# RMS statistics of the ten input tiles: squares taken mostly from the resident tiles instead of second loads, with the last tile's load issued earlier

A Trainium2 kernel in raw Bass, reviewed for correctness before it was run.

## The reference

~~~python
import math
import jax
import jax.numpy as jnp
from jax import lax
import numpy as np
D_MODEL = 1024
BATCH = 1
SEQ = 1024
DEPTH = 1
GRID_W = 64
CTX_LEN = 256
HY_WIDTH = D_MODEL // 4
NA_HEAD_DIM = 64
NA_WIDTH = D_MODEL // 2
NA_HEADS = NA_WIDTH // NA_HEAD_DIM
LRU_WIDTH = D_MODEL // 4
LRU_BLOCKS = 4
MIX_WIDTH = HY_WIDTH + NA_WIDTH + LRU_WIDTH
IN_WIDTH = 3 * HY_WIDTH + 3 * NA_WIDTH + 2 * LRU_WIDTH
HY_ORDER = 2
HY_SHORT_CONV = 3
HY_BANDS = 16
HY_EMB = 2 * HY_BANDS + 1
HY_FILTER_HIDDEN = 64
HY_FAST_DECAY = 0.3
HY_SLOW_DECAY = 1.5
HY_DECAY_TARGET = 1e-2
NA_WIN_ROWS = 8
NA_WIN_COLS = 16
NA_COL_BLOCK = 16
NA_KEY_COLS = 32
LRU_CONV = 4
LRU_C = 8.0
D_FF = -(-8 * D_MODEL // (3 * 256)) * 256
RMS_EPS = 1e-6
NEG_INF = -1e30
kernel_name = 'hybrid_hyena_natten_rglru_diffusion_block'
def rmsnorm(x, g):
    xf = x.astype(jnp.float32)
    y = xf * lax.rsqrt(jnp.mean(xf * xf, axis=-1, keepdims=True) + RMS_EPS)
    return (y * g.astype(jnp.float32)).astype(x.dtype)
def modulation(cond, w, b):
    m = jax.nn.silu(cond) @ w + b
    return jnp.split(m, 6, axis=-1)
def conv_centred(x, w, b):
    K = w.shape[0]
    L = x.shape[1]
    pl = K // 2
    pr = K - 1 - pl
    xp = jnp.pad(x, ((0, 0), (pl, pr), (0, 0)))
    y = b
    for k in range(K):
        y = y + w[k] * xp[:, k:k + L]
    return y
def hyena_filters(L, f_w1, f_b1, f_w2, f_b2, f_w3, f_freq):
    t = jnp.arange(L, dtype=jnp.float32) / L
    bands = jnp.arange(1, HY_BANDS + 1, dtype=jnp.float32)
    ang = 2.0 * math.pi * t[:, None] * bands[None, :]
    z = jnp.concatenate([t[:, None], jnp.cos(ang), jnp.sin(ang)], axis=-1)
    h = jnp.sin(f_freq[0] * (z @ f_w1 + f_b1))
    h = jnp.sin(f_freq[1] * (h @ f_w2 + f_b2))
    k = (h @ f_w3).astype(jnp.float32).reshape(L, HY_ORDER, 2, HY_WIDTH)
    deltas = jnp.abs(jnp.linspace(math.log(HY_DECAY_TARGET) / HY_FAST_DECAY,
                                  math.log(HY_DECAY_TARGET) / HY_SLOW_DECAY,
                                  HY_WIDTH, dtype=jnp.float32))
    k = k * jnp.exp(-t[:, None, None, None] * deltas)
    kf = k[:, :, 0]
    kb = k[:, :, 1]
    k_circ = jnp.concatenate([kf, jnp.zeros_like(kf[:1]), kb[:0:-1]], axis=0)
    k_circ = k_circ / jnp.sum(jnp.abs(k_circ), axis=0, keepdims=True)
    return jnp.fft.rfft(k_circ, axis=0)
def fft_conv(u, k_f):
    L = u.shape[1]
    U = jnp.fft.rfft(u, n=2 * L, axis=1)
    return jnp.fft.irfft(U * k_f[None], n=2 * L, axis=1)[:, :L]
def hyena_mixer(p, conv_w, conv_b, filt, hy_bias):
    L = p.shape[1]
    u = conv_centred(p, conv_w, conv_b).astype(jnp.float32)
    v, x1, x2 = jnp.split(u, 3, axis=-1)
    k_f = hyena_filters(L, *filt)
    z = v
    for n, gate in enumerate((x1, x2)):
        z = gate * (fft_conv(z, k_f[:, n]) + hy_bias[n].astype(jnp.float32) * z)
    return z
def na_static(grid_w):
    n_cb = grid_w // NA_COL_BLOCK
    qc = np.arange(grid_w).reshape(n_cb, NA_COL_BLOCK)
    kc0 = np.clip(np.arange(n_cb) * NA_COL_BLOCK - NA_WIN_COLS // 2, 0, grid_w - NA_KEY_COLS)
    kc = kc0[:, None] + np.arange(NA_KEY_COLS)[None, :]
    start = np.clip(qc - NA_WIN_COLS // 2, 0, grid_w - NA_WIN_COLS)
    valid = (kc[:, None, :] >= start[:, :, None]) & (kc[:, None, :] < start[:, :, None] + NA_WIN_COLS)
    dc = np.clip(kc[:, None, :] - qc[:, :, None], -(NA_WIN_COLS - 1), NA_WIN_COLS - 1) + NA_WIN_COLS - 1
    return kc, valid, dc
def na_latent(q, k, v, k_ctx, v_ctx, rpb, rows):
    B, L, H, dh = q.shape
    kr = min(NA_WIN_ROWS, rows)
    kc, valid, dc = na_static(GRID_W)
    n_cb = kc.shape[0]
    n_loc = kr * NA_KEY_COLS
    scale = dh ** -0.5
    valid = jnp.asarray(valid)[:, :, None, :]
    qg = q.reshape(B, rows, n_cb, NA_COL_BLOCK, H, dh).transpose(1, 0, 4, 2, 3, 5)
    kg = k.reshape(B, rows, GRID_W, H, dh).transpose(0, 3, 1, 2, 4)
    vg = v.reshape(B, rows, GRID_W, H, dh).transpose(0, 3, 1, 2, 4)
    kcx = k_ctx.transpose(0, 2, 1, 3)
    vcx = v_ctx.transpose(0, 2, 1, 3)
    def row_step(args):
        q_r, r = args
        rs = jnp.clip(r - kr // 2, 0, rows - kr)
        k_blk = lax.dynamic_slice_in_dim(kg, rs, kr, axis=2)[:, :, :, kc]
        v_blk = lax.dynamic_slice_in_dim(vg, rs, kr, axis=2)[:, :, :, kc]
        s_loc = jnp.einsum('bhnqd,bhrnkd->bhnqrk', q_r, k_blk).astype(jnp.float32) * scale
        dr = rs + jnp.arange(kr) - r + NA_WIN_ROWS - 1
        bias = rpb[:, dr][:, :, dc].transpose(0, 2, 3, 1, 4)
        s_loc = jnp.where(valid, s_loc + bias[None].astype(jnp.float32), NEG_INF)
        s_ctx = jnp.einsum('bhnqd,bhcd->bhnqc', q_r, kcx).astype(jnp.float32) * scale
        s = jnp.concatenate([s_loc.reshape(B, H, n_cb, NA_COL_BLOCK, n_loc), s_ctx], axis=-1)
        p = jax.nn.softmax(s, axis=-1)
        p_loc = p[..., :n_loc].reshape(B, H, n_cb, NA_COL_BLOCK, kr, NA_KEY_COLS).astype(v.dtype)
        p_ctx = p[..., n_loc:].astype(v.dtype)
        return (jnp.einsum('bhnqrk,bhrnkd->bhnqd', p_loc, v_blk)
                + jnp.einsum('bhnqc,bhcd->bhnqd', p_ctx, vcx))
    o = lax.map(row_step, (qg, jnp.arange(rows)))
    return o.transpose(1, 0, 3, 4, 2, 5).reshape(B, L, H * dh)
def attn_ctx(q, k, v):
    B, Lc, H, dh = q.shape
    s = jnp.einsum('bqhd,bkhd->bhqk', q, k).astype(jnp.float32) * (dh ** -0.5)
    p = jax.nn.softmax(s, axis=-1).astype(v.dtype)
    return jnp.einsum('bhqk,bkhd->bqhd', p, v).reshape(B, Lc, H * dh)
def linear_scan(a, b, h0, reverse):
    idx = -1 if reverse else 0
    b = b.at[:, idx].add(a[:, idx] * h0)
    def combine(e1, e2):
        a1, b1 = e1
        a2, b2 = e2
        return a1 * a2, a2 * b1 + b2
    _, h = lax.associative_scan(combine, (a, b), reverse=reverse, axis=1)
    return h
def rglru_coeffs(u, wa, ba, wi, bi, lam):
    B, L, C = u.shape
    ub = u.reshape(B, L, LRU_BLOCKS, C // LRU_BLOCKS)
    r = jax.nn.sigmoid(jnp.einsum('blnc,ncd->blnd', ub, wa.astype(jnp.float32)).reshape(B, L, C) + ba)
    i = jax.nn.sigmoid(jnp.einsum('blnc,ncd->blnd', ub, wi.astype(jnp.float32)).reshape(B, L, C) + bi)
    log_a = -LRU_C * r * jax.nn.softplus(-lam.astype(jnp.float32))
    a = jnp.exp(log_a)
    b = jnp.sqrt(-jnp.expm1(2.0 * log_a)) * (i * u)
    return a, b
def lru_mixer(p, pc, conv_w, conv_b, wa, ba, wi, bi, lam, with_ctx_out):
    xr, xg = jnp.split(p, 2, axis=-1)
    xr_c, xg_c = jnp.split(pc, 2, axis=-1)
    u = conv_centred(xr, conv_w, conv_b).astype(jnp.float32)
    u_c = conv_centred(xr_c, conv_w, conv_b).astype(jnp.float32)
    h_lat = 0.0
    h_ctx = 0.0
    for d, rev in enumerate((False, True)):
        a_c, b_c = rglru_coeffs(u_c, wa[d], ba[d], wi[d], bi[d], lam[d])
        hc = linear_scan(a_c, b_c, jnp.zeros_like(b_c[:, 0]), rev)
        h_end = hc[:, 0] if rev else hc[:, -1]
        a_l, b_l = rglru_coeffs(u, wa[d], ba[d], wi[d], bi[d], lam[d])
        h_lat = h_lat + linear_scan(a_l, b_l, h_end, rev)
        h_ctx = h_ctx + hc
    y = (h_lat * jax.nn.gelu(xg.astype(jnp.float32))).astype(p.dtype)
    if not with_ctx_out:
        return y, None
    yc = (h_ctx * jax.nn.gelu(xg_c.astype(jnp.float32))).astype(p.dtype)
    return y, yc
def mixer(h, hc, rows, with_ctx_out, w_in, w_out, hy_conv_w, hy_conv_b, hy_filt, hy_bias, na_rpb, lru_params):
    B, L, _ = h.shape
    Lc = hc.shape[1]
    s1 = 3 * HY_WIDTH
    s2 = s1 + 3 * NA_WIDTH
    p = h @ w_in
    pc = hc @ w_in
    y_hy = hyena_mixer(p[..., :s1], hy_conv_w, hy_conv_b, hy_filt, hy_bias).astype(h.dtype)
    qkv = p[..., s1:s2].reshape(B, L, 3, NA_HEADS, NA_HEAD_DIM)
    qkv_c = pc[..., s1:s2].reshape(B, Lc, 3, NA_HEADS, NA_HEAD_DIM)
    y_na = na_latent(qkv[:, :, 0], qkv[:, :, 1], qkv[:, :, 2], qkv_c[:, :, 1], qkv_c[:, :, 2], na_rpb, rows)
    y_lru, yc_lru = lru_mixer(p[..., s2:], pc[..., s2:], *lru_params, with_ctx_out)
    y = jnp.concatenate([y_hy, y_na, y_lru], axis=-1) @ w_out
    if not with_ctx_out:
        return y, None
    yc_hy = hyena_mixer(pc[..., :s1], hy_conv_w, hy_conv_b, hy_filt, hy_bias).astype(hc.dtype)
    yc_na = attn_ctx(qkv_c[:, :, 0], qkv_c[:, :, 1], qkv_c[:, :, 2])
    yc = jnp.concatenate([yc_hy, yc_na, yc_lru], axis=-1) @ w_out
    return y, yc
def swiglu(h, w_gu, w_down):
    g, u = jnp.split(h @ w_gu, 2, axis=-1)
    return (jax.nn.silu(g) * u) @ w_down
def setup_inputs(seed: int = 0) -> dict:
    key = jax.random.key(seed)
    ks = jax.random.split(key, 32)
    f32 = jnp.float32
    D = D_MODEL
    blk = LRU_WIDTH // LRU_BLOCKS
    def nrm(i, shape, scale):
        return scale * jax.random.normal(ks[i], shape, f32)
    a8 = jax.random.uniform(ks[28], (DEPTH, 2, LRU_WIDTH), f32, 0.9, 0.999)
    a_base = a8 ** (1.0 / LRU_C)
    lru_lam = jnp.log(a_base) - jnp.log1p(-a_base)
    return {
        'x': nrm(0, (BATCH, SEQ, D), 1.0),
        'c': nrm(1, (BATCH, D), 1.0),
        'ctx': nrm(2, (BATCH, CTX_LEN, D), 1.0),
        'c_ctx': nrm(3, (D,), 1.0),
        'ada_w': nrm(4, (DEPTH, D, 6 * D), D ** -0.5),
        'ada_b': nrm(5, (DEPTH, 6 * D), 0.02),
        'g_mix_pre': 1.0 + nrm(6, (DEPTH, D), 0.02),
        'g_mix_post': 1.0 + nrm(7, (DEPTH, D), 0.02),
        'g_ffn_pre': 1.0 + nrm(8, (DEPTH, D), 0.02),
        'g_ffn_post': 1.0 + nrm(9, (DEPTH, D), 0.02),
        'w_in': nrm(10, (DEPTH, D, IN_WIDTH), D ** -0.5),
        'w_out': nrm(11, (DEPTH, MIX_WIDTH, D), MIX_WIDTH ** -0.5),
        'hy_conv_w': nrm(12, (DEPTH, HY_SHORT_CONV, 3 * HY_WIDTH), HY_SHORT_CONV ** -0.5),
        'hy_conv_b': nrm(13, (DEPTH, 3 * HY_WIDTH), 0.02),
        'hy_f_w1': nrm(14, (DEPTH, HY_EMB, HY_FILTER_HIDDEN), HY_EMB ** -0.5),
        'hy_f_b1': nrm(15, (DEPTH, HY_FILTER_HIDDEN), 0.02),
        'hy_f_w2': nrm(16, (DEPTH, HY_FILTER_HIDDEN, HY_FILTER_HIDDEN), HY_FILTER_HIDDEN ** -0.5),
        'hy_f_b2': nrm(17, (DEPTH, HY_FILTER_HIDDEN), 0.02),
        'hy_f_w3': nrm(18, (DEPTH, HY_FILTER_HIDDEN, HY_ORDER * 2 * HY_WIDTH), HY_FILTER_HIDDEN ** -0.5),
        'hy_f_freq': 1.0 + nrm(19, (DEPTH, 2, HY_FILTER_HIDDEN), 0.1),
        'hy_bias': nrm(20, (DEPTH, HY_ORDER, HY_WIDTH), 1.0),
        'na_rpb': nrm(21, (DEPTH, NA_HEADS, 2 * NA_WIN_ROWS - 1, 2 * NA_WIN_COLS - 1), 0.02),
        'lru_conv_w': nrm(22, (DEPTH, LRU_CONV, LRU_WIDTH), LRU_CONV ** -0.5),
        'lru_conv_b': nrm(23, (DEPTH, LRU_WIDTH), 0.02),
        'lru_wa': nrm(24, (DEPTH, 2, LRU_BLOCKS, blk, blk), blk ** -0.5),
        'lru_ba': nrm(25, (DEPTH, 2, LRU_WIDTH), 0.02),
        'lru_wi': nrm(26, (DEPTH, 2, LRU_BLOCKS, blk, blk), blk ** -0.5),
        'lru_bi': nrm(27, (DEPTH, 2, LRU_WIDTH), 0.02),
        'lru_lam': lru_lam,
        'ffn_w_gu': nrm(29, (DEPTH, D, 2 * D_FF), D ** -0.5),
        'ffn_w_down': nrm(30, (DEPTH, D_FF, D), D_FF ** -0.5),
    }
def reference(x, c, ctx, c_ctx, ada_w, ada_b, g_mix_pre, g_mix_post, g_ffn_pre, g_ffn_post,
              w_in, w_out, hy_conv_w, hy_conv_b, hy_f_w1, hy_f_b1, hy_f_w2, hy_f_b2, hy_f_w3,
              hy_f_freq, hy_bias, na_rpb, lru_conv_w, lru_conv_b, lru_wa, lru_ba, lru_wi, lru_bi,
              lru_lam, ffn_w_gu, ffn_w_down):
    rows = x.shape[1] // GRID_W
    xc = ctx
    for l in range(DEPTH):
        with_ctx_out = l < DEPTH - 1
        sh_m, sc_m, gt_m, sh_f, sc_f, gt_f = [t[:, None, :] for t in modulation(c, ada_w[l], ada_b[l])]
        csh_m, csc_m, cgt_m, csh_f, csc_f, cgt_f = modulation(c_ctx, ada_w[l], ada_b[l])
        h = rmsnorm(x, g_mix_pre[l]) * (1.0 + sc_m) + sh_m
        hc = rmsnorm(xc, g_mix_pre[l]) * (1.0 + csc_m) + csh_m
        hy_filt = (hy_f_w1[l], hy_f_b1[l], hy_f_w2[l], hy_f_b2[l], hy_f_w3[l], hy_f_freq[l])
        lru_params = (lru_conv_w[l], lru_conv_b[l], lru_wa[l], lru_ba[l], lru_wi[l], lru_bi[l], lru_lam[l])
        y, yc = mixer(h, hc, rows, with_ctx_out, w_in[l], w_out[l], hy_conv_w[l], hy_conv_b[l],
                      hy_filt, hy_bias[l], na_rpb[l], lru_params)
        x = x + gt_m * rmsnorm(y, g_mix_post[l])
        h = rmsnorm(x, g_ffn_pre[l]) * (1.0 + sc_f) + sh_f
        x = x + gt_f * rmsnorm(swiglu(h, ffn_w_gu[l], ffn_w_down[l]), g_ffn_post[l])
        if with_ctx_out:
            xc = xc + cgt_m * rmsnorm(yc, g_mix_post[l])
            hc = rmsnorm(xc, g_ffn_pre[l]) * (1.0 + csc_f) + csh_f
            xc = xc + cgt_f * rmsnorm(swiglu(hc, ffn_w_gu[l], ffn_w_down[l]), g_ffn_post[l])
    return x
_drawn_inputs = setup_inputs
def setup_inputs(seed=0):
    import zlib
    import numpy as np
    out = dict(_drawn_inputs(seed))
    spreads = {}
    factors = {'g_mix_pre': 4.864,
     'g_mix_post': 5.205,
     'g_ffn_pre': 15.207,
     'g_ffn_post': 62.247,
     'hy_conv_b': 8.0,
     'hy_f_b1': 8.0,
     'hy_f_b2': 8.0,
     'hy_f_freq': 8.0,
     'na_rpb': 200.0,
     'lru_conv_b': 2.729,
     'lru_ba': 64.0,
     'lru_bi': 64.0}
    for name, (base, spread) in spreads.items():
        noise = np.random.default_rng([zlib.crc32(name.encode()), seed]).standard_normal(out[name].shape)
        drawn = base * np.exp(spread * noise) if base else spread * noise
        out[name] = jnp.asarray(drawn.astype(out[name].dtype))
    for name, factor in factors.items():
        out[name] = (out[name] * factor).astype(out[name].dtype)
    return out
~~~

## The kernel before

This version passed the check below.

Parts that the change does not touch are left out, as marked.

~~~python
import math
from contextlib import ExitStack
import numpy as np
import concourse.bass as bass
from concourse import mybir
F32 = mybir.dt.float32
F32R = mybir.dt.float32r
ALU = mybir.AluOpType
ACT = mybir.ActivationFunctionType
AX = mybir.AxisListType.X
ds = bass.ds
P = 128
D = 1024
SEQ = 1024
CTX = 256
KT = D // P
HALF = 512
GRID_W = 64
ROWS = SEQ // GRID_W
HY = D // 4
HEADS = 8
DH = 64
WIN_R, WIN_C = 8, 16
FF = 2816
FT = FF // P
ALL = CTX + SEQ
NEG = -1e30
EPS = 1e-6
MAGIC = 12582912.0
TWO_PI_HEAD = 6.28125
TWO_PI_REST = 2.0 * math.pi - TWO_PI_HEAD
J_OUT, J_PRE = 0, 16
E_OUT = 0
RAD = 8
TAPS = ((0, 0), (1, 2), (1, 0), (1, 3), (1, 1), (0, 3), (0, 1), (0, 2))
TILE = tuple(4 * par + i for par, i in TAPS)
DVE_SPLIT = (2, 4, 6)
PART = (1, 0, 1, 0, 1, 0, 0, 1)
TURNS = ((0, 2), (2, 6), (6, 10))
PLUS, MINUS = (0, 7, 1, 6), (4, 3, 5, 2)
J_DN = J_PRE + FT
J_D2 = J_DN + FT
NP = 5
M_LAST = (2, 3, 0, 1, 4, 5, 6, 7)
FEATS = (18, 19, 20, 21) + tuple(range(6)) + tuple(range(10, 18)) + tuple(range(6, 10))
THIRDS = ((0, 448), (448, 896), (896, ALL))
HALVES = ((CTX, CTX + HALF), (CTX + HALF, ALL))
def lat_jobs():
    out = [(fi, *THIRDS[c]) for c in range(3) for fi in range(2)]
    for fi in range(2, len(FEATS)):
        out += [(fi, a, z) for a, z in (THIRDS if 10 <= fi < 18 else HALVES)]
    return out
JOBS = lat_jobs()
FIRST = [min(j for j, job in enumerate(JOBS) if job[0] == fi) for fi in range(len(FEATS))]
LAST = [max(j for j, job in enumerate(JOBS) if job[0] == fi) for fi in range(len(FEATS))]
GATES_AFTER = {7: 0, 8: 1, 11: 2, 13: 3}
PAIRS = ((0, 4), (2, 6), (1, 5), (3, 7))
FORWARD_AT = {23: (0, 0), 24: (0, 1), 38: (1, 0), 39: (1, 1)}
INVERSE_AT = {35: (0, 0), 36: (0, 1), 50: (1, 0), 51: (1, 1)}
TURN_AT = {22: (0, 1), 25: (2, 3), 41: (4, 5)}
ACT_ONLY = 20
RSQ2 = math.sqrt(0.5)
def host_tables():
    t = np.arange(SEQ)
    g = np.arange(P)
    ktab = np.zeros((P, 4, 2, 2, 4, P))
    for m in range(4):
        f, sign = (256 * (m // 2) + g, 1.0) if m % 2 == 0 else (256 * (m // 2) + 255 - g, -1.0)
        for par in range(2):
            for i in range(4):
                th = np.pi * (((256 * i + 2 * g + par)[:, None] * (2 * f + 1)[None, :]) % 4096) / 2048
                ktab[:, m, 0, par, i], ktab[:, m, 1, par, i] = np.cos(th), -sign * np.sin(th)
    selc = np.zeros((P, 2))
    for r in range(4):
        selc[32 * r, 0], selc[32 * r + 1, 1] = 1.0, 1.0
    a = np.arange(P)
    th = np.stack([np.pi * (((8 * a[:, None] + b) * (2 * a[None, :] + 1)) % 4096) / 2048 for b in range(RAD)])
    ftab = np.stack([np.cos(th), -np.sin(th)], 2)
    order = [b for pair in PAIRS for b in pair]
    itab = ftab.transpose(3, 0, 2, 1)[:, order]
    ftab = ftab.transpose(1, 0, 2, 3)[:, order]
    tt = t.astype(np.float32) / np.float32(SEQ)
# ... lines 83 to 100 left out
    return {
        "ktab": np.ascontiguousarray(ktab.reshape(P, 8 * SEQ).astype(np.float32)),
        "selc": np.ascontiguousarray(selc.astype(np.float32)),
        "ftab": np.ascontiguousarray(ftab.reshape(P, RAD * 2 * P).astype(np.float32)),
        "itab": np.ascontiguousarray(itab.reshape(P, RAD * 2 * P).astype(np.float32)), "zfeat": np.ascontiguousarray(z),
        "decay": np.ascontiguousarray(decay.reshape(4, P, 2, HY).transpose(1, 2, 0, 3).reshape(P, KT, HY)),
        "mask": np.ascontiguousarray(mask.astype(np.float32)), "ident": np.eye(P, dtype=np.float32),
        "ones": np.ones((P, P), np.float32),
    }
KROWS = 12
KIND_COLS = ((0, 24), (8, 32), (40, 24))
BLOCK_COLS = (0, 8, 24, 40)
TABLES = ((0, 1, False), (0, 0, True), (0, 2, True), (1, 0, False), (1, 2, False), (1, 1, True))
T_AT = (544, 0, 928, 1472, 2400, 1760)
T_ZERO = (288, 1216, 2144)
T_COLS = 2688
BIAS_R, BIAS_C = 23, 47
# ... lines 118 to 123 left out
BLOCKS_Q = blocks()
EARLY = (0, 1, 6, 7, 2, 3, 4)
RESTS_DVE = (12,)
VALUES_ACT = (6, 8, 10, 12, 14, 16)
VALUES_DVE = tuple(g for g in range(18) if g not in VALUES_ACT)
LAST_USE = [max(i for i, b in enumerate(BLOCKS_Q) if b[2] == kind) for kind in range(6)]
def program(nc, A, out):
    ctx = ExitStack()
    with ctx:
# ... lines 133 to 135 left out
        def sem(name):
            return ctx.enter_context(nc.semaphore(name))
        P_HY, P_Q, P_KV, P_XG, H_, S_, SM = 24576, 49152, 65536, 116736, 124928, 157696, 206848
        arena = nc.alloc_sbuf_tensor("arena", [P, 212832 // 4], F32)
# ... lines 140 to 150 left out
        xm = at("xm", H_ + 40960, [KT, ALL])
        eo = at("eo", P_HY, [RAD, 2, 2 * HY])
        eo_lo = at("eo_lo", P_HY, [RAD, 2, 2 * HY], F32R)
        eo_hi = at("eo_hi", 57344, [RAD, 2, 2 * HY], F32R)
        kev = at("kev", 106496, [2, 2, 2 * HY])
        ktmp = at("ktmp", 122880, [2 * HY])
# ... lines 157 to 179 left out
        late_tiles = [at("late0", H_ + 30720, [2, ALL]), at("late1", H_ + 71680, [2, ALL])]
        def xin_all(n):
            return late_tiles[n - 8][:, :, 6 * P:10 * P] if n >= 8 else xin[n % 6][:].rearrange("p (a c) -> p a c", a=2)
        def xin_cols(n, k):
            return xin_all(n)[:, k // 4, (k % 4) * P:(k % 4 + 1) * P]
        xstat = [at(f"xstat{r}", a, [D]) for r, a in enumerate((S_ + 32768, S_ + 36864, H_ + 12288))]
        xres = at("xres", S_ + 32768, [2, D])
        V_ = P_KV + 20480
# ... lines 188 to 195 left out
        XR_ = P_KV + 40960
        fx = at("fx", P_HY, [90, HY])
        tabs = at("tabs", XR_ + 2048, [4, 2, P])
        kf0 = [at("kf0", V_, [6, 2, HY]), at("kf0b", XR_ + 6144, [2, 2, HY])]
        kf1 = at("kf1", P_Q, [RAD, 2, HY])
        mix_hy = at("mix_hy", P_HY, [2, SEQ])
        kh = [at("kh0", 0, [ALL], F32R), at("kh1", H_, [ALL], F32R)]
# ... lines 203 to 240 left out
        T_OFF = (40960, 57344, 73728, 24576, 90112)
# ... lines 242 to 285 left out
        dsh = small("dsh", [4])
        ssq = small("ssq", [10])
        rx = small("rx", [10])
        ninv = small("ninv", [4])
# ... lines 290 to 296 left out
        ps = ctx.enter_context(nc.psum_tensor("ps", [P, 8, 512], F32))
# ... lines 298 to 305 left out
        spec = nc.dram_tensor("spec", (2, RAD, P, 2, HY), F32, kind="Internal").ap()
# ... lines 307 to 314 left out
        par_ld, flt_ld, dec_ld = sem("par_ld"), sem("flt_ld"), sem("dec_ld")
        x_ld = [sem(f"x_ld{r}") for r in range(6)]
        xs_ld = [sem(f"xs_ld{r}") for r in range(3)]
        dchain = sem("dchain")
        achain = sem("achain")
        cols_ps, cols_ok = sem("cols_ps"), sem("cols_ok")
        silt_ok, sil_ok, silp_ok = sem("silt_ok"), sem("sil_ok"), sem("silp_ok")
        f_ps, f_arg, f_sin = sem("f_ps"), sem("f_arg"), sem("f_sin")
        k_ps, k_abs, k_eo, k_fix, kc_ok = [sem(n) for n in ("k_ps", "k_abs", "k_eo", "k_fix", "kc_ok")]
        amix_ok = sem("amix_ok")
        x_sq, x_rs, x_sqrt, x_n, x_tp, x_mod, x_hi, x_lo = [sem("x_" + n) for n in ("sq", "rs", "sqrt", "n", "tp", "mod", "hi", "lo")]
        lw_ld, l_conv, l_gp, l_gate, l_dve, l_act, l_done, lam_a, lam_d = [
            sem(n) for n in ("lw_ld", "l_conv", "l_gp", "l_gate", "l_dve", "l_act", "l_done", "lam_a", "lam_d")]
# ... lines 328 to 332 left out
        rpad = nc.dram_tensor("rpad", (HEADS, BIAS_R, BIAS_C), F32, kind="Internal").ap()
        rskew = nc.dram_tensor("rskew", (HEADS, 16, BIAS_R, 32), F32, kind="Internal").ap()
# ... lines 335 to 342 left out
        a0_ld, A0_LD0 = kraw_ld, 64
        a1_ld, A1_LD0 = x_ld[2:], 16
        p1_out, P1_OUT0 = ks_out, 256
        cg_out, CG_OUT0 = ada_ld, 256
# ... lines 347 to 349 left out
        u_ok, U_OK0 = kv_ok, 8
        t_sum, T_SUM0 = k_eo, 16
        th_ok, TH_OK0 = x_hi, 24
        tl_ok, TL_OK0 = x_mod, 24
# ... lines 354 to 369 left out
        p1_d = nc.dram_tensor("p1_d", (FT, P, HALF), F32, kind="Internal").ap()
        cg_d = nc.dram_tensor("cg_d", (FT, P, HALF), F32, kind="Internal").ap()
        act_d = nc.dram_tensor("act_d", (2, FT, P, HALF), F32, kind="Internal").ap()
        x1_d = nc.dram_tensor("x1_d", (P, KT * HALF), F32, kind="Internal").ap()
        late_ld = [sem("late_ld0"), sem("late_ld1")]
        o_tp, o_ev, st_out = sem("o_tp"), sem("o_ev"), [sem("st_out0"), sem("st_out1")]
        block = ctx.enter_context(nc.Block())
# ... lines 377 to 383 left out
        V_ROWS = {}
# ... lines 385 to 395 left out
        TILES = [(c_tok, t) for t in range(2)] + [(x_tok, t) for t in range(KT)]
        HS = [slice(0, HALF), slice(HALF, SEQ)]
# ... lines 398 to 430 left out
        def mixed_channels(c):
            return (mix_hy[:, c, :].rearrange("p (a b) -> p b a", b=RAD),
                    ps[:, 4 + 2 * c:6 + 2 * c, :].rearrange("p x (b a) -> p (x b) a", a=P))
        def z_view(ap, q):
# ... lines 435 to 444 left out
        def _(sp):
# ... lines 446 to 456 left out
            for name in ("hy_conv_w", "hy_conv_b", "lru_conv_w", "lru_conv_b", "lru_ba", "lru_bi", "lru_lam"):
                src = A[name][0].rearrange("r n -> (r n)") if len(A[name].shape) == 3 else A[name][0]
                src = r8(src)
                sp.dma_start(rowsB[off:off + src.shape[0], :], src).then_inc(par_ld, 16)
# ... lines 461 to 466 left out
                sp.dma_start(raw[:, b, 0:nk * P].rearrange("p (k n) -> p k n", n=P), src).then_inc(raw_ld[b], 16)
            def phase(J0, pairs, src, begin=1):
                with sp.Fori(begin, pairs) as i:
                    for b in range(2):
                        raw_dma(b, i * 2 + (J0 + b), src(i, b))
            def pair0(J0, src):
                for b in range(2):
                    raw_dma(b, J0 + b, src(0, b), first=J0 == 0)
            src_o = lambda i, b: w_out[:, :, ds((i * 2 + b) * P, P)]
            src_d = lambda j: w_dn[:, j % 3 * KT:min(j % 3 * KT + KT, FT), j // 3 * P:(j // 3 + 1) * P]
            def ada_dma(dst, q, n, src, landed):
                if n is not None:
                    sp.wait_ge(mod_rd, n)
                sp.dma_start(dst[:, q, :].rearrange("p (k n) -> p k n", n=P), src).then_inc(landed[q], 16)
            def lat_raw(fi):
                if fi >= 2:
                    sp.wait_ge(llo, fi - 1)
                f = FEATS[fi]
                sp.dma_start(raw[:, fi % 2, :].rearrange("p (k n) -> p k n", n=P), w_in[:, :, f * P:(f + 1) * P]).then_inc(lraw_ld[fi % 2], 16)
            sp.dma_start(hrow[0:1, :], A["hy_bias"].rearrange("a o c -> a (o c)")).then_inc(par_ld, 16)
            def k_raw(n):
                if n >= 2:
                    sp.wait_ge(klo, n - 1)
                sp.dma_start(raw[:, n % 2, :], A["ktab"][:, (n - n % 2 + PART[n]) * SEQ:(n - n % 2 + PART[n] + 1) * SEQ]).then_inc(kraw_ld[n % 2], 16)
            sp.wait_ge(rz_ok, 1)
            sp.dma_start(rpad.rearrange("h r c -> h (r c)"), zpad[0:HEADS, :]).then_inc(rz_ld, 16)
            k_raw(0)
            k_raw(1)
            for q in range(4):
                sp.dma_start(ada0[q][:], ada[:, :, q * HALF:(q + 1) * HALF]).then_inc(mix_ld[q], 16)
            def x_dma(n):
                src, t = TILES[n]
                landed = late_ld[n - 8] if n >= 8 else x_ld[n % 6]
                sp.dma_start(xin_all(n), src[t * P:(t + 1) * P, :].rearrange("p (a c) -> p a c", a=2)).then_inc(landed, 16)
            def spectrum_store(n):
                m, ri = n // 2, PART[n]
                sp.wait_ge(kv_ok, n + 1)
                for side, j in enumerate((PLUS[m], MINUS[m])):
                    for o in range(2):
                        sp.dma_start(spec[o, j, :, ri, :], kev[:, n % 2, side, o * HY:(o + 1) * HY]).then_inc(ks_out[n % 2], 16)
            k_raw(2)
            sp.wait_ge(ada_mm, 1)
            for n in range(4):
                x_dma(n)
            sp.wait_ge(ada_mm, 2)
            x_dma(4)
            x_dma(5)
            k_raw(3)
            spectrum_store(0)
            sp.wait_ge(ada_mm, 4)
            x_dma(8)
            k_raw(4)
            sp.wait_ge(x_sq, 10)
            x_dma(9)
            spectrum_store(1)
            k_raw(5)
            spectrum_store(2)
            k_raw(6)
            spectrum_store(3)
            k_raw(7)
            sp.wait_ge(x_tp, KT)
            x_dma(6)
            x_dma(7)
            spectrum_store(4)
            sp.wait_ge(klo, 7)
            lat_raw(0)
            spectrum_store(5)
            sp.wait_ge(klo, 8)
            lat_raw(1)
            spectrum_store(6)
            spectrum_store(7)
            for r in range(2):
                sp.wait_ge(ks_out[r], 256)
            for g, name in enumerate(("lru_wa", "lru_wi")):
                for d in range(2):
                    for c in range(2):
                        for e in range(2):
                            sp.dma_start(l_w[64 * e:64 * e + 64, g * 4 + d * 2 + c, :], A[name][0, d, 2 * c + e]).then_inc(lw_ld, 16)
            for fi in range(2, 4):
                lat_raw(fi)
            sp.wait_ge(rz_ld, 16)
            sp.dma_start(rpad[:, 4:19, 8:39], A["na_rpb"][0]).then_inc(rp_ld, 16)
            sp.wait_ge(rp_ld, 16)
            for c in range(16):
                sp.dma_start(rskew[:, c], rpad[:, :, 15 - c:47 - c]).then_inc(rs_ld, 16)
            for fi in range(4, 10):
                lat_raw(fi)
            sp.wait_ge(l_conv, 2)
            def fft_tables(n):
                o, part = n // 4, n % 4
                src = A["ftab" if part < 2 else "itab"]
                sp.dma_start(tabs[:].rearrange("p b r n -> p (b r n)"), src[:, (part % 2) * 8 * P:(part % 2 + 1) * 8 * P]).then_inc(tab_ld, 16)
            def fft_filter(o):
                for j in range(RAD):
                    dst = kf1[:, j] if o else kf0[0][:, j] if j < 6 else kf0[1][:, j - 6]
                    sp.dma_start(dst, spec[o, j]).then_inc(kspec_ld[o], 16)
            lat_raw(10)
            lat_raw(11)
            sp.wait_ge(l_done, 4)
            fft_tables(0)
            fft_filter(0)
            for j in range(FIRST[10], len(JOBS)):
                fi = JOBS[j][0]
                if j == FIRST[fi] and fi + 2 < len(FEATS):
                    lat_raw(fi + 2)
                if j in FORWARD_AT:
# ... lines 573 to 587 left out
            sp.wait_ge(rs_ld, 256)
            sp.wait_ge(ljob, len(JOBS))
            sp.dma_start(mask[:], A["mask"]).then_inc(mask_ld, 16)
            bias_dma(0)
# ... lines 592 to 685 left out
                if u:
                    act_store(u - 1, 1)
                if u in (2, 3):
                    act0_dma(u - 2)
                if u == FT - 1:
                    act0_dma(2)
                act_store(u, 0)
            act_store(FT - 1, 1)
            act1_dma(0)
            act1_dma(1)
            sp.wait_ge(x1_out, X1_OUT0 + 16)
            for i in range(FT):
                if i + 2 < FT:
                    rows_dma(i + 2)
                    if i + 3 < FT:
                        act0_dma(i + 3)
                    act1_dma(i + 2)
                else:
                    raw_dma(i % 2, J_DN + i + 2, src_d(i + 2 - FT))
                if i in (4, 6, 8, 10):
                    c = (i - 4) * KT * HALF // 8
                    sp.dma_start(x1h[0][:].rearrange("p k n -> p (k n)")[:, c:c + KT * HALF // 4],
                                 x1_d[:, c:c + KT * HALF // 4]).then_inc(x1_ld, 16)
            def outputs(q):
                sp.wait_ge(o_ev, q + 1)
                sp.dma_start(out[0, q * P:(q + 1) * P, :], xres[:, q % 2, :]).then_inc(st_out[q % 2], 16)
            for j in range(2, 24):
                raw_dma(j % 2, J_D2 + j, src_d(j), FT - 2 * KT if j % 3 == 2 else KT)
                if j in (11, 14, 17, 20):
                    outputs((j - 11) // 3)
            for q in range(4):
                sp.wait_ge(o_ev, 5 + q)
                sp.dma_start(out[0, (4 + q) * P:(5 + q) * P, :], ost[:, q, :]).then_inc(st_out[q % 2], 16)
            for b in range(2):
                sp.wait_ge(st_out[b], 64)
        @block.scalar
        def _(act):
            def split(J, half, b):
                act.wait_ge(raw_ld[b], half * 16 + 16)
                if not isinstance(J, int) or J >= 2:
                    act.wait_ge(job_done, J - 1)
                act.activation(w_hi[:, b, :], raw[:, b, :], ACT.Copy).then_inc(hi_done, 1)
            def stats_dma(n):
                src, t = TILES[n]
                act.dma_start(xstat[n % 3][:], src[t * P:(t + 1) * P, :]).then_inc(xs_ld[n % 3], 16)
            def mean_square(n):
                if n:
                    act.wait_ge(x_sq, n)
                act.wait_ge(xs_ld[n % 3], 16 * (n // 3 + 1))
                act.activation(xstat[n % 3][:], xstat[n % 3][:], ACT.Square, accum_out=ssq[:, n:n + 1]).then_inc(x_sq, 1)
                if n + 3 < len(TILES):
                    act.wait_ge(x_sq, n + 1)
                    stats_dma(n + 3)
            act.dma_start(zf[0:33, :], A["zfeat"]).then_inc(flt_ld, 16)
            act.dma_start(w12[0:33, 0, :], A["hy_f_w1"][0]).then_inc(flt_ld, 16)
            for j in range(2):
                act.dma_start(w12[64 * j:64 * j + 64, 1, :], A["hy_f_w2"][0]).then_inc(id_ld, 16)
            for j in range(2):
                act.dma_start(w3s[64 * j:64 * j + 64].rearrange("p o x c -> p (o x c)"), A["hy_f_w3"][0]).then_inc(dec_ld, 16)
            act.dma_start(dec[:], A["decay"]).then_inc(dec_ld, 16)
            stats_dma(0)
            stats_dma(1)
            for layer, dst in ((0, h1), (1, h2f)):
                act.wait_ge(f_arg, layer + 1)
                act.activation(dst[:], farg[:], ACT.Sin).then_inc(f_sin, 1)
                if layer == 0:
                    act.wait_ge(k_e, 1)
                    stats_dma(2)
            act.wait_ge(cols_ok, 1)
            act.activation(sil_t[:], colA[:, 0:16], ACT.Tanh, scale=0.5).then_inc(silt_ok, 1)
            act.wait_ge(lam_d, 1)
            act.activation(lam[:, 1, :], lam[:, 0, :], ACT.Exp, scale=-1.0).then_inc(lam_a, 1)
            def k_head(n):
                act.wait_ge(kraw_ld[n % 2], 16 * (n // 2 + 1))
                if n >= 2:
                    act.wait_ge(kjob, n - 1)
                act.activation(w_hi[:, n % 2, :], raw[:, n % 2, :], ACT.Copy).then_inc(khi, 1)
            k_head(0)
            mean_square(0)
            mean_square(1)
            def filter_head(k):
                act.activation(eo_hi[:, k].rearrange("p x c -> p (x c)"), eo[:, k].rearrange("p x c -> p (x c)"), ACT.Copy).then_inc(e_hi, 1)
            for t in range(RAD):
                if t:
                    act.wait_ge(k_eo, 4 * (t // 2) + 3 + t % 2)
                else:
                    act.wait_ge(k_fix, 1)
                if t >= 2:
                    act.wait_ge(k_max, t - 1)
                act.activation(kabs[t % 2][:], eo[:, TILE[t]], ACT.Abs).then_inc(k_abs, 1)
                filter_head(TILE[t])
            k_head(1)
            mean_square(2)
            mean_square(3)
            def mod_rows(ch):
                act.wait_ge(ada_mm, ch + 1)
                if ch == 0:
                    act.wait_ge(rz_ld, 16)
                if ch >= 2:
                    act.wait_ge(mod_done, 2 + 4 * (ch - 1))
                act.activation(arow[:, ch % 2, :], ps[:, 6 - 2 * (ch % 2), :], ACT.Copy).then_inc(arow_ok, 1)
            def head_of(J):
                split(J, J // 2, J % 2)
            def normalise(n):
                if n >= 8:
                    act.wait_ge(late_ld[n - 8], 16)
                else:
                    act.wait_ge(x_ld[n % 6], 16 * (n // 6 + 1))
                act.activation(xin_all(n), xin_all(n), ACT.Copy, scale=rx[:, n:n + 1]).then_inc(x_n, 1)
            def input_heads(G, half):
                a, z = TURNS[G]
                for k in range(4 * half, 4 * half + 4):
                    act.wait_ge(x_mod, KT * G + k + 1)
                    act.activation(ha_hi[:, k, a * P:z * P], xm[:, k, a * P:z * P], ACT.Copy).then_inc(x_hi, 1)
            def spectrum_copy(n):
                act.wait_ge(kjob, n + 1)
                if n:
                    act.wait_ge(kv_rd, n)
                act.activation(ktmp[:], ps[:, 2 * (n % 2), :], ACT.Copy).then_inc(kc_ok, 1)
            mod_rows(0)
            mod_rows(1)
            mean_square(4)
            mean_square(5)
            mean_square(6)
            act.wait_ge(k_bias, 1)
            spectrum_copy(0)
            k_head(2)
            mean_square(7)
            mod_rows(2)
            mod_rows(3)
            mean_square(8)
            mean_square(9)
            act.wait_ge(x_rs, 1)
            act.activation(rx[:], rx[:], ACT.Sqrt).then_inc(x_sqrt, 1)
            spectrum_copy(1)
            k_head(3)
            act.wait_ge(x_r, 1)
            for n in range(4):
                normalise(n)
            spectrum_copy(2)
            k_head(4)
            input_heads(0, 0)
            normalise(4)
            normalise(5)
            spectrum_copy(3)
            k_head(5)
            input_heads(0, 1)
            spectrum_copy(4)
            k_head(6)
            input_heads(1, 0)
            normalise(6)
            normalise(7)
            spectrum_copy(5)
            k_head(7)
            input_heads(1, 1)
            normalise(8)
            normalise(9)
            def lat_split(fi):
                b = fi % 2
                act.wait_ge(lraw_ld[b], 16 * (fi // 2 + 1))
                if fi >= 2:
                    act.wait_ge(ljob, LAST[fi - 2] + 1)
                else:
                    act.wait_ge(kjob, 7 + fi)
                act.activation(w_hi[:, b, :], raw[:, b, :], ACT.Copy).then_inc(lhi, 1)
            def lat_out(j):
                act.wait_ge(ljob, j + 1)
                pieces = lat_pieces(j)
                for i, (dst, src, scale) in enumerate(pieces):
                    ins = act.activation(dst, src, ACT.Copy, scale=scale)
                ins.then_inc(lfree[j % 2], 1)
            PARTS = ((0, 256), (256, 512), (768, 512))
            def lru_gates(q):
                c, d, b = q // 2, q % 2, q % 2
                if q == 0:
                    act.wait_ge(lam_d, 2)
# ... lines 862 to 898 left out
            def key_heads(hp):
# ... lines 900 to 905 left out
                ins.then_inc(kh_ok, 1)
            for j in range(len(JOBS)):
                fi = JOBS[j][0]
                for c in TURN_AT.get(j, ()):
# ... lines 910 to 914 left out
                if j == 5:
                    lat_split(2)
                elif 6 <= j != FIRST[6] and j == FIRST[fi] and fi + 1 < len(FEATS):
                    lat_split(fi + 1)
                if j == 7:
# ... lines 920 to 922 left out
                if j % 2 or j >= ACT_ONLY:
# ... lines 924 to 927 left out
                    if j == FIRST[18]:
                        act.wait_ge(p_ok, 2)
                    if j == len(JOBS) - 1:
                        act.wait_ge(ljob, len(JOBS))
                        for r in range(2):
                            act.wait_ge(lfree[r], 26)
# ... lines 934 to 959 left out
            for n in range(33):
                if n < 32:
                    kind = BLOCKS_Q[n % 8][2]
                    L = BLOCKS_Q[n % 8][3] + CTX
                    for e in range(2):
                        act.wait_ge(mx_ok, 2 * n + e + 1)
                        act.activation(pr[:, n % 2, e, 0:L], pr[:, n % 2, e, 0:L], ACT.Exp, scale=-1.0,
                                       bias=amin[:, n % 2, e:e + 1], accum_out=asum[:, n % 2, e:e + 1]).then_inc(exp_ok, 1)
                        if n == e == 0:
                            act.wait_ge(z_tp, 1)
# ... lines 970 to 993 left out
            def evac_out(j):
                act.wait_ge(job_done, J_OUT + j + 1)
                if j >= KT:
                    act.activation(sq1[:, j % 8, :], ps[:, j % 2, :], ACT.Square)
                act.activation(yo[j // 8][:, j % 8, :], ps[:, j % 2, :], ACT.Copy).then_inc(acc_free, 1)
            def root(N):
# ... lines 1000 to 1005 left out
            def x1_squares(h, ks):
                dst = sq1 if h else x1sq
                for k in ks:
                    act.wait_ge(n_x1, KT * h + k + 1)
                    if h and k == 0:
                        act.wait_ge(n_sum, 3)
                    act.activation(dst[:, k, :], x1h[h][:, k, :], ACT.Square).then_inc(n_sq, 1)
            for j in range(8):
                evac_out(j)
# ... lines 1015 to 1116 left out
            def down_out(k):
                act.wait_ge(job_done, J_D2 + 3 * k + 3)
                if k >= 3:
                    act.wait_ge(y_add, k - 2)
                act.activation(sq[:, k % 2, :] if k else sqf[:], ps[:, 2 + k % 2, :], ACT.Square).then_inc(y_sq, 1)
                if k >= 2:
                    act.wait_ge(t_tp, 4 + k - 1)
# ... lines 1124 to 1142 left out
        def _(pool):
# ... lines 1144 to 1190 left out
            input_rests(2, 1)
            for fi in range(2, len(FEATS)):
                lat_rest(fi)
            def key_rests(hp):
# ... lines 1195 to 1205 left out
            def bias_table(hp, kind):
# ... lines 1207 to 1210 left out
                for e in range(2):
                    if hp == kind == 0 and e == 1:
                        pool.wait_ge(v_tp, 18)
                    pool.tensor_tensor(tb[e][:, T_AT[kind]:T_AT[kind] + KROWS * w].rearrange("p (g k r) -> p g k r", k=w, r=4),
                                       gt[hp % 2][:, e, m0:m0 + KROWS, k0:k0 + w].rearrange("p (g r) k -> p g k r", r=4),
                                       mask[:, off:off + KROWS * w].rearrange("p (g k r) -> p g k r", k=w, r=4), ALU.add).then_inc(t_ok, 1)
            pool.wait_ge(ljob, len(JOBS))
            key_rests(0)
            pool.wait_ge(mask_ld, 16)
# ... lines 1220 to 1260 left out
        def _(dve):
# ... lines 1262 to 1315 left out
            def window_taps(p, x):
                dve.wait_ge(k_ps, 2 * p + x + 1)
                for e in range(2):
                    k = TILE[2 * p + e]
                    dve.tensor_tensor(eo[:, k, x].rearrange("p (o c) -> p o c", o=2),
                                      ps[:, 2 * e + x, :].rearrange("p (o c) -> p o c", o=2),
                                      dec[:, k:k + 1, :].broadcast_to([P, 2, HY]), ALU.mult).then_inc(k_eo, 1)
            x_, e_, two_sp, mlam, z_, z2, poly = (lam[:, r, :] for r in (0, 1, 2, 3, 4, 5, 6))
            dve.wait_ge(cols_ok, 1)
# ... lines 1325 to 1328 left out
            window_taps(0, 1)
            dve.wait_ge(k_eo, 3)
            link(dve.tensor_tensor(efix[0:1, :], eo[0:1, 0, 0, :], eo[0:1, 0, 1, :], ALU.add))
            link(dve.tensor_scalar(eo[0:1, 0], efix[0:1, :].unsqueeze(1).broadcast_to([1, 2, 2 * HY]), 0.5, None, ALU.mult))
# ... lines 1333 to 1337 left out
            dve.tensor_copy(silp[:, :, 0:2], sil[:].rearrange("p a k -> p k a")).then_inc(sil_ok, 1)
            for p in range(1, RAD // 2):
                window_taps(p, 0)
                larger(2 * p - 2)
                window_taps(p, 1)
                larger(2 * p - 1)
            tap_rest(2)
            larger(RAD - 2)
            tap_rest(4)
            larger(RAD - 1)
            tap_rest(6)
            dve.wait_ge(k_eo, 4 * RAD // 2)
            link(dve.tensor_copy(one_row[0:1, :], ones[0:1, :]))
            dve.wait_ge(k_acc, RAD)
            dve.wait_ge(par_ld, 16 * 17)
            link(dve.tensor_tensor(hrow[0:1, :], hrow[0:1, :], ps[0:1, 5, :], ALU.mult))
# ... lines 1354 to 1398 left out
            lam_series()
            dve.wait_ge(x_sq, 10)
            dve.tensor_scalar(rx[:], ssq[:], 1.0 / D, EPS, ALU.mult, ALU.add).then_inc(x_rs, 1)
            dve.wait_ge(x_sqrt, 1)
            link(dve.reciprocal(rx[:], rx[:]))
# ... lines 1404 to 1537 left out
            def by_filter(o, w, free):
# ... lines 1539 to 1547 left out
                def sums(j):
# ... lines 1549 to 1552 left out
                    link.mark(dve.tensor_tensor(fx[:, re, :], fx[:, m[0], :], fx[:, m[1], :], ALU.subtract))
                dve.wait_ge(kspec_ld[o], 16 * RAD)
                products(0)
                for j in range(RAD):
                    cross(j)
                    if j + 1 < RAD:
                        products(j + 1)
                    else:
# ... lines 1561 to 1619 left out
            def zero_blocks(e):
                for z in T_ZERO:
                    ins = dve.memset(tb[e][:, z:z + CTX], 0.0)
                ins.then_inc(tz_ok, 1)
            dve.wait_ge(ljob, len(JOBS))
            zero_blocks(0)
            for g in VALUES_DVE:
# ... lines 1627 to 1631 left out
            for n in range(34):
                if n < 32:
# ... lines 1634 to 1638 left out
                    for e in range(2):
                        dve.wait_ge(t_ok, 12 * hp + 2 * kind + e + 1)
                        dve.tensor_tensor_reduce(out=pr[:, n % 2, e, 0:L + CTX], in0=s_flat(e, kind), in1=tb[e][:, at0:at0 + L + CTX],
                                                 scale=-1.0, scalar=3.0e38, op0=ALU.add, op1=ALU.min,
                                                 accum_out=amin[:, n % 2, e:e + 1]).then_inc(mx_ok, 1)
                    if n == 0:
                        dve.wait_ge(z_tp, 2)
# ... lines 1646 to 1677 left out
            def add_mixed(h, k):
                T = KT * h + k
# ... lines 1680 to 1762 left out
            for k in range(KT):
                add_mixed(1, k)
                if k in (1, 4, 6):
                    first_sum((1, 4, 6).index(k) + 2)
                if k >= 4:
                    square_sums(1, range(k - 3, k - 2))
# ... lines 1769 to 1881 left out
        def _(pe):
# ... lines 1883 to 1910 left out
            def taps(p, x):
                if p:
                    pe.wait_ge(k_eo, 4 * p - 2 + 2 * x)
                for e in range(2):
                    par, i = TAPS[2 * p + e]
# ... lines 1916 to 1920 left out
            def spectrum(n):
# ... lines 1922 to 1935 left out
                def tap_rests(last):
                    for i, k in enumerate(TILE):
                        if n == 0:
                            if i in DVE_SPLIT:
                                pe.wait_ge(e_lod, DVE_SPLIT.index(i) + 1)
                            else:
                                pe.wait_ge(e_lo, i + 1 - sum(d < i for d in DVE_SPLIT))
# ... lines 1943 to 1989 left out
            def filter_norm(t):
                pe.wait_ge(k_max, t + 1)
                pe.matmul(ps[:, 5, :], ones[:], kmax[t % 3][:], start=t == 0, stop=t == RAD - 1).then_inc(k_acc, 1)
            for p in range(RAD // 2):
                taps(p, 0)
                taps(p, 1)
# ... lines 1996 to 1999 left out
            mod_sums(0)
            filter_norm(RAD - 4)
            filter_norm(RAD - 3)
            mod_sums(1)
            pe.wait_ge(k_eo, 2 * RAD)
            spectrum(0)
            filter_norm(RAD - 2)
            filter_norm(RAD - 1)
            mod_columns(0)
            norm_columns()
# ... lines 2010 to 2051 left out
            def turn_channels(c):
# ... lines 2053 to 2055 left out
                if c == 4:
                    pe.wait_ge(f1_ev, 7)
                for t in range(RAD):
                    bank = 4 + 2 * (c % 2) + t // 4
                    ins = pe.transpose(ps[:, bank, (t % 4) * P:(t % 4 + 1) * P], conv[:, c % 2, t::RAD], ident[:])
                ins.then_inc(c_tp, 1)
            def forward(o, part):
# ... lines 2063 to 2086 left out
            pe.wait_ge(kv_rd, 8)
            for j in range(len(JOBS)):
                if j in TURN_AT:
                    if j == min(TURN_AT):
# ... lines 2091 to 2125 left out
            for g in range(18):
# ... lines 2127 to 2130 left out
                if g - 4 in VALUES_ACT:
                    pe.wait_ge(v_ev, VALUES_ACT.index(g - 4) + 1)
                elif g >= 4:
                    pe.wait_ge(v_ed, VALUES_DVE.index(g - 4) + 1)
                for j in range(4):
                    if g < 16:
# ... lines 2137 to 2143 left out
                ins.then_inc(v_tp, 1)
            pe.wait_ge(v_ev, len(VALUES_ACT))
            pe.wait_ge(v_ed, len(VALUES_DVE))
            for c in range(2):
                for t in range(RAD):
                    ins = pe.transpose(ps[:, 4 + 2 * c + t // 4, (t % 4) * P:(t % 4 + 1) * P], p_hy[:, 4 + c, t * P:(t + 1) * P], ident[:])
                ins.then_inc(z_tp, 1)
# ... lines 2151 to 2182 left out
            def out_heads(ks, x):
                pe.wait_ge(hi_done, J_OUT + 1)
                for k in ks:
                    if x is hm_hi:
                        pe.wait_ge(m_hi, EARLY.index(k) + 1)
                    else:
                        pe.wait_ge(m_lo, EARLY.index(k) + 1)
                    pe.matmul(ps[:, 0, :], w_hi[:, 0, k * P:(k + 1) * P], x[k][:], start=x is hm_hi and k == EARLY[0], stop=False)
            for n in range(34):
# ... lines 2192 to 2382 left out
_INS = ['x', 'c', 'ctx', 'c_ctx', 'ada_w', 'ada_b', 'g_mix_pre', 'g_mix_post', 'g_ffn_pre', 'g_ffn_post',
# ... lines 2384 to 2386 left out
def kernel(**inputs):
# ... lines 2388 to 2393 left out
    for name, a in arrays.items():
        aps[name] = nc.dram_tensor(f"in_{name}", a.shape, mybir.dt.from_np(a.dtype), kind="ExternalInput").ap()
    out = nc.dram_tensor("out_y", (1, SEQ, D), F32, kind="ExternalOutput").ap()
# ... lines 2397 to 2400 left out
~~~

## The change

The mean squares of the input tiles needed a second copy of every tile, streamed through three statistics buffers. This version keeps such copies only for tiles 6, 7 and 8. Tiles 0 to 5 and 9 are squared directly from the tiles later normalised, with the unused squares written to `xstat[0]`. Tile 9 is loaded as soon as the filter taps are windowed, and the order of the squares follows the arrival of the data, which saves seven tile loads.

~~~diff
--- before.py
+++ after.py
@@ -34,8 +34,9 @@
 RAD = 8
 TAPS = ((0, 0), (1, 2), (1, 0), (1, 3), (1, 1), (0, 3), (0, 1), (0, 2))
 TILE = tuple(4 * par + i for par, i in TAPS)
 DVE_SPLIT = (2, 4, 6)
+SQUARES = (6, 7, 8, 0, 1, 2, 3, 9, 4, 5)
 PART = (1, 0, 1, 0, 1, 0, 0, 1)
 TURNS = ((0, 2), (2, 6), (6, 10))
 PLUS, MINUS = (0, 7, 1, 6), (4, 3, 5, 2)
 J_DN = J_PRE + FT
@@ -507,18 +508,18 @@
             k_raw(2)
             sp.wait_ge(ada_mm, 1)
             for n in range(4):
                 x_dma(n)
+            sp.wait_ge(k_eo, 2 * RAD)
+            x_dma(9)
             sp.wait_ge(ada_mm, 2)
             x_dma(4)
             x_dma(5)
             k_raw(3)
             spectrum_store(0)
             sp.wait_ge(ada_mm, 4)
             x_dma(8)
             k_raw(4)
-            sp.wait_ge(x_sq, 10)
-            x_dma(9)
             spectrum_store(1)
             k_raw(5)
             spectrum_store(2)
             k_raw(6)
@@ -726,32 +727,34 @@
                     act.wait_ge(job_done, J - 1)
                 act.activation(w_hi[:, b, :], raw[:, b, :], ACT.Copy).then_inc(hi_done, 1)
             def stats_dma(n):
                 src, t = TILES[n]
-                act.dma_start(xstat[n % 3][:], src[t * P:(t + 1) * P, :]).then_inc(xs_ld[n % 3], 16)
+                act.dma_start(xstat[n - 6][:], src[t * P:(t + 1) * P, :]).then_inc(xs_ld[n - 6], 16)
             def mean_square(n):
-                if n:
-                    act.wait_ge(x_sq, n)
-                act.wait_ge(xs_ld[n % 3], 16 * (n // 3 + 1))
-                act.activation(xstat[n % 3][:], xstat[n % 3][:], ACT.Square, accum_out=ssq[:, n:n + 1]).then_inc(x_sq, 1)
-                if n + 3 < len(TILES):
-                    act.wait_ge(x_sq, n + 1)
-                    stats_dma(n + 3)
+                place = SQUARES.index(n)
+                if place:
+                    act.wait_ge(x_sq, place)
+                if n in (6, 7, 8):
+                    act.wait_ge(xs_ld[n - 6], 16)
+                    act.activation(xstat[n - 6][:], xstat[n - 6][:], ACT.Square, accum_out=ssq[:, n:n + 1]).then_inc(x_sq, 1)
+                else:
+                    act.wait_ge(late_ld[1] if n == 9 else x_ld[n], 16)
+                    act.activation(xstat[0][:].rearrange("p (a c) -> p a c", a=2), xin_all(n), ACT.Square, accum_out=ssq[:, n:n + 1]).then_inc(x_sq, 1)
             act.dma_start(zf[0:33, :], A["zfeat"]).then_inc(flt_ld, 16)
             act.dma_start(w12[0:33, 0, :], A["hy_f_w1"][0]).then_inc(flt_ld, 16)
             for j in range(2):
                 act.dma_start(w12[64 * j:64 * j + 64, 1, :], A["hy_f_w2"][0]).then_inc(id_ld, 16)
             for j in range(2):
                 act.dma_start(w3s[64 * j:64 * j + 64].rearrange("p o x c -> p (o x c)"), A["hy_f_w3"][0]).then_inc(dec_ld, 16)
             act.dma_start(dec[:], A["decay"]).then_inc(dec_ld, 16)
-            stats_dma(0)
-            stats_dma(1)
+            stats_dma(6)
+            stats_dma(7)
             for layer, dst in ((0, h1), (1, h2f)):
                 act.wait_ge(f_arg, layer + 1)
                 act.activation(dst[:], farg[:], ACT.Sin).then_inc(f_sin, 1)
                 if layer == 0:
                     act.wait_ge(k_e, 1)
-                    stats_dma(2)
+                    stats_dma(8)
             act.wait_ge(cols_ok, 1)
             act.activation(sil_t[:], colA[:, 0:16], ACT.Tanh, scale=0.5).then_inc(silt_ok, 1)
             act.wait_ge(lam_d, 1)
             act.activation(lam[:, 1, :], lam[:, 0, :], ACT.Exp, scale=-1.0).then_inc(lam_a, 1)
@@ -760,10 +763,10 @@
                 if n >= 2:
                     act.wait_ge(kjob, n - 1)
                 act.activation(w_hi[:, n % 2, :], raw[:, n % 2, :], ACT.Copy).then_inc(khi, 1)
             k_head(0)
-            mean_square(0)
-            mean_square(1)
+            mean_square(6)
+            mean_square(7)
             def filter_head(k):
                 act.activation(eo_hi[:, k].rearrange("p x c -> p (x c)"), eo[:, k].rearrange("p x c -> p (x c)"), ACT.Copy).then_inc(e_hi, 1)
             for t in range(RAD):
                 if t:
@@ -774,10 +777,9 @@
                     act.wait_ge(k_max, t - 1)
                 act.activation(kabs[t % 2][:], eo[:, TILE[t]], ACT.Abs).then_inc(k_abs, 1)
                 filter_head(TILE[t])
             k_head(1)
-            mean_square(2)
-            mean_square(3)
+            mean_square(8)
             def mod_rows(ch):
                 act.wait_ge(ada_mm, ch + 1)
                 if ch == 0:
                     act.wait_ge(rz_ld, 16)
@@ -803,19 +805,18 @@
                     act.wait_ge(kv_rd, n)
                 act.activation(ktmp[:], ps[:, 2 * (n % 2), :], ACT.Copy).then_inc(kc_ok, 1)
             mod_rows(0)
             mod_rows(1)
-            mean_square(4)
-            mean_square(5)
-            mean_square(6)
+            for n in range(4):
+                mean_square(n)
             act.wait_ge(k_bias, 1)
             spectrum_copy(0)
             k_head(2)
-            mean_square(7)
+            mean_square(9)
             mod_rows(2)
             mod_rows(3)
-            mean_square(8)
-            mean_square(9)
+            mean_square(4)
+            mean_square(5)
             act.wait_ge(x_rs, 1)
             act.activation(rx[:], rx[:], ACT.Sqrt).then_inc(x_sqrt, 1)
             spectrum_copy(1)
             k_head(3)
~~~

## The check

The check is the build for the chip, then a run in the instruction-level simulator with its race detector on. The run must end, and the outputs must be finite and agree with the reference within bounds. The ways it can end:

A. it passes
B. a data race: two accesses to the same memory (SBUF, PSUM or DRAM) that nothing orders, a PSUM bank conflict among them
C. a semaphore race: a wait that different increments can meet, or an increment or clear that is not ordered with a wait and can change what the wait sees
D. deadlock or hang: instructions wait on each other for ever, whether the build finds the cycle, the simulator stops, or the run times out
E. NaN or inf turns up in an output or on the way
F. wrong values: finite, but they differ from the reference by more than the check allows
G. a read of memory that was never written or still holds another tile's data, or an access out of bounds
H. the build refuses the kernel: no space, an operand or instruction that the hardware rules do not allow, or a check of the builder such as low-precision accumulation
I. the chip stops the program with an error

## The review, before the run

**Place of tile 9 (least trust).** `x_dma(9)` used to wait for `x_sq` 10 and now waits for `k_eo` 16.
- `late1` starts at H_+71680 = 196608. Columns 768 to 1279 of its two rows are bytes 199680–201728 and 204800–206848.
- `xstat[1]` is 194560–198656 and `xstat[0]` is 190464–194560, so neither meets the written bytes.
- The free stretch above `xstat[1]`, 198656–206848, is 8192 bytes. That is exactly the size of `dec` ([8, 256] fp32).
- The last reader of `dec` is `window_taps`, whose instructions make 4 × 2 × 2 = 16 increments of `k_eo`. If `dec` is the tenant, the new wait is the exact release.
- The two `kabs` buffers also total 8192 bytes, and `larger` reads them after `k_eo` 16. If they sat here, this would be a race. Their definitions are not shown. The choice of `k_eo` rather than `k_max` points to `dec`.
- `xm` shares these bytes, but it is written only after normalisation and so after `x_sq` 10.

**Statistics buffers.**
- `stats_dma` runs for 6, 7 and 8 into `xstat[0..2]`, one load each, and each wait is for 16. The third load keeps its `k_e` guard.
- `xstat[0]` becomes the dump for seven further squares. `act.wait_ge(x_sq, place)` orders each after all earlier squares, so the write-after-write is covered. The first dump has place 3, after tile 6.
- The ACT order is 6, 7, 8, 0, 1, 2, 3, 9, 4, 5. This equals `SQUARES`, so each wait equals the count already issued.
- The total stays 10 for DVE's `x_sq` wait.

**Resident tiles.**
- Tiles 0 to 5 wait for `x_ld[n]` at 16, which is their first load.
- The second loads into slots 0 and 1 wait for `x_tp` 8. That follows `x_sq` 10, `x_rs`, `x_sqrt`, `x_r`, `normalise` and the transposes.
- The in-place `normalise` follows every square through the same chain.
- The reuse `a1_ld, A1_LD0 = x_ld[2:], 16` still sees 16. `xs_ld` now ends at 16 instead of 64/48/48. No shown alias uses it.

**Deadlock.**
- SP runs `k_raw(2)`, `ada_mm` 1, tiles 0–3, `k_eo` 16, tile 9, `ada_mm` 2, tiles 4 and 5, `k_raw(3)`, `spectrum_store(0)`.
- `k_eo` 16 needs the PE taps, the DVE windows and the first five passes of ACT's `kabs` loop. That loop follows only squares 6 and 7, whose loads ACT issued itself. Nothing there needs a later SP command.
- ACT needs tiles 0–3 before `spectrum_copy(0)`. SP issues them before it waits on `kv_ok`.
- Tile 9 is needed before `mod_rows(2)`, and SP has issued it before waiting for `ada_mm` 2.
- Tiles 4 and 5 precede `spectrum_store(0)`. No cycle remains.

**Removed SP wait.** Later SP work does not depend on it. `spectrum_store(1)` needs `spectrum_copy(1)`, which ACT runs after `x_rs`. `x_dma(6)` and `x_dma(7)` have `x_tp`.

**Semaphores.** `k_eo` is incremented in DVE order, and its reuse as `t_sum` starts from the same 16. `late_ld[1]` still gets one load, and two ACT waits on 16 are harmless.

**Shapes and numerics.**
- `xin_all(n)` and the rearranged `xstat[0]` are both [128, 2, 512], 1024 values per row.
- The accumulator output is [128, 1] over two free dimensions. The Trainium skill's page "ScalarE activation tables: per-element evaluation and per-set limits" says results are added along the free dimension. A builder that wanted one free dimension would object, but nothing shown suggests it.
- Each square reads the raw tile before scaling and fills its own `ssq` column, so all ten are written before `rx`.

Chances: A 0.80, B 0.09, C 0.02, D 0.03, E 0.01, F 0.02, G 0.01, H 0.02, I 0.00.

Forecast: A

## The result

The version passed the check. It also gave the right result on a Trainium2 chip.

## Which parts matter

Each of these was run through the same check:

- the change without its part at lines 511 to 520 (from `sp.wait_ge(ada_mm, 2)`) of the kernel before: deadlocked ("DeadlockException: Deadlock detected! / simulate(): machine quiescent with 41 timeline(s) still parked — deadlock: /   core 0 I-1409: parked on DeviceAcquire { device: Engine { engine: Activation, component: WAIT_STAGE }, role: OTHER, parts: DeviceParts { mask: 65535, mode: 0 } }")
- the change without its part at lines 730 to 747 (from `act.dma_start(xstat[n % 3][:], src[t * P:(t + 1) * P, :]).then_inc(xs_`) of the kernel before: deadlocked ("DeadlockException: Deadlock detected! / simulate(): machine quiescent with 55 timeline(s) still parked — deadlock: /   core 0 I-1345: parked on SemWait { wait: SyncWait { sync_type: semaphore, id: 184, ant_name: Some("x_sq"), wait_mode: sem_ge_imm, wait_value: Some(6), wait_reg: None }, receive_overhead_ns: 4 }")

## Why

**The move of `x_dma(9)` out from behind `sp.wait_ge(x_sq, 10)` is needed for the run to end.** Tile 9 is now squared from its resident place, and ACT waits for the load with `act.wait_ge(late_ld[1] if n == 9 else x_ld[n], 16)`.

- On ACT, `mean_square(9)` stands after `k_head(2)` and before `mod_rows(2)`. Its place in `SQUARES` is 7, so `x_sq` is 7 at most until it ends.
- In the old SP order, `sp.wait_ge(x_sq, 10)` stands directly before `x_dma(9)`. ACT would wait for the load, and the load would wait for ten squares.
- The run without the SP part deadlocked with 41 timelines parked. The printed message names only Activation's wait stage, not a semaphore. The cycle above is read from the code and fits it.

In the new SP order the load stands after tiles 0 to 3 and before `sp.wait_ge(ada_mm, 2)`. Its gate, `sp.wait_ge(k_eo, 2 * RAD)`, needs the taps, the windows and the first five passes of ACT's `kabs` loop (its last pass itself waits for `k_eo` 16). Of the squares, only 6 and 7 stand before that loop on ACT, and ACT issues their loads itself. A load placed after `spectrum_store(1)` should hang again. That store waits for `kv_ok` 2, which should follow `spectrum_copy(1)`, and ACT reaches that copy only after square 9 (not run).

**The wait in `mean_square` must count places, not tile numbers.** The squares run in the order 6, 7, 8, 0, 1, 2, 3, 9, 4, 5, which equals `SQUARES`. `act.wait_ge(x_sq, place)` therefore asks for exactly the squares already issued.

The run that kept the old functions and the first two old loads still called `mean_square(6)` first. The old `act.wait_ge(x_sq, n)` then asked for 6 squares while all of them stood behind it on ACT. The message shows this: `x_sq`, `wait_value: Some(6)`.

**The shared dump `xstat[0]`.** Seven squares write into it after square 6 has used it in place. Each waits for all earlier squares, so the writes are ordered. `xm` covers the same bytes later, but it is written after `normalise`, which follows `x_rs` and so `x_sq` 10.

**The resident tiles.** `normalise` scales in place, and a square taken after it would give a wrong mean. ACT waits for `x_rs`, which DVE gives after `x_sq` 10, before any `normalise`. The second loads on `x_ld[0]` and `x_ld[1]` wait for `sp.wait_ge(x_tp, KT)`, so a wait for 16 there can be met only by the first load.

**The place of tile 9.** Its bytes are 199680–201728 and 204800–206848, clear of `xstat[0]` and `xstat[1]`. `window_taps` gives 4 × 2 × 2 = 16 increments of `k_eo`, so the gate opens after the last window has read `dec`.

**What stays open.** The early tenant of 198656–206848 is not in the printed code. The size fits `dec`, and also the two `kabs` buffers, which `larger` should read after `k_eo` 16. The passing race check shows no unordered access, but not whether `k_eo` 16 is the exact release. A smaller count was not run. The regrouped square calls were not left out by themselves, and no run gives the time gained.

## On a chip

The version also gave the right result on a Trainium2 chip, so the run itself is confirmed there. Load timing can differ on a chip, but each new square waits for its load's full count of 16, which by the Trainium skill's page "DMA: Bandwidth & Descriptors" is the only value that means all data has landed. How much time the change saves is shown by nothing above.

## The review in hindsight

The forecast was right. The deciding step was the walk through SP and ACT in code order: "Tile 9 is needed before `mod_rows(2)`, and SP has issued it before waiting for `ada_mm` 2." The run without the SP part shows that the old placement, behind `sp.wait_ge(x_sq, 10)`, deadlocks; places in between were not run.

The count "The ACT order is 6, 7, 8, 0, 1, 2, 3, 9, 4, 5. This equals `SQUARES`, so each wait equals the count already issued" was the other one that mattered. The second run stops on precisely that kind of wait, at value 6.

The review put least trust in the bytes of tile 9 and gave a race 0.09. It worked out the ranges and said that the definitions of `kabs` were not shown, naming `dec` only as the likely tenant. That was fair, and the runs do not settle it further than the absence of a race. No real flaw shows in the argument.

## What to carry to other kernels

When a statistic is taken from a resident tile in place of a second copy, the load becomes a producer for the statistic, so check that no load that feeds the statistic still waits, directly or through other waits, for the completed statistics. When work is reordered, waits that use the item's own number as a count must be rewritten to use its place in the new order; the first item can otherwise wait for items that stand behind it on the same engine. For a load moved earlier, work out its bytes and find the last reader and the last writer of whatever lives there.
